# A change to a kernel

A Trainium2 kernel in Tile. Each change is traced through the code before it is run; then its result is given, and at the end why.

## The inputs

From the reference program:

~~~python
D_MODEL = 1024
BATCH = 1
SEQ = 1024
DEPTH = 1
DEC_BATCH = 8
DEC_SEQ = 8
PAST_LEN = 8192
PAGE_SIZE = 128
BRANCH_W = D_MODEL // 2
N_BRANCH = 3
N_POOL_GROUPS = 4
POOL_WINDOWS = (2, 4, 8, 16)
POOL_GROUP_W = BRANCH_W // N_POOL_GROUPS
POOL_BUF = max(POOL_WINDOWS) - 1
CONV_WIDTH = 31
CONV_BUF = CONV_WIDTH - 1
N_MEM = 256
N_XHEADS = 4
XHEAD_DIM = BRANCH_W // N_XHEADS
N_IN_SLICES = 7
IN_COLS = N_IN_SLICES * BRANCH_W + N_BRANCH * D_MODEL
EPS = 1e-6
kernel_name = "hybrid_pool_conv_memattn_decoder_step"
_drawn_inputs = setup_inputs
def setup_inputs(seed: int = 0) -> dict:
    key = jax.random.key(seed)
    ks = jax.random.split(key, 24)
    f = jnp.float32
    W = BRANCH_W
    nrm = lambda k, shape, s: jax.random.normal(k, shape, f) * s
    return {
        "x_prompt": nrm(ks[0], (BATCH, SEQ, D_MODEL), 1.0),
        "x_sample": nrm(ks[1], (DEC_BATCH, DEC_SEQ, D_MODEL), 1.0),
        "state_pool": nrm(ks[2], (DEPTH, DEC_BATCH, POOL_BUF, W), 1.0),
        "state_conv": nrm(ks[3], (DEPTH, DEC_BATCH, CONV_BUF, W), 0.5),
        "cache_mem_k": nrm(ks[4], (DEPTH, DEC_BATCH, N_MEM, N_XHEADS, XHEAD_DIM), 1.0),
        "cache_mem_v": nrm(ks[5], (DEPTH, DEC_BATCH, N_MEM, N_XHEADS, XHEAD_DIM), 1.0),
        "mem_prompt": nrm(ks[6], (BATCH, N_MEM, D_MODEL), 1.0),
        "norm_pre": 1.0 + nrm(ks[7], (DEPTH, D_MODEL), 0.05),
        "norm_post": 1.0 + nrm(ks[8], (DEPTH, D_MODEL), 0.05),
        "mem_norm": 1.0 + nrm(ks[9], (DEPTH, D_MODEL), 0.05),
        "w_mem_kv": nrm(ks[10], (DEPTH, D_MODEL, 2 * W), D_MODEL ** -0.5),
        "w_in": nrm(ks[11], (DEPTH, D_MODEL, IN_COLS), D_MODEL ** -0.5),
        "pool_w": nrm(ks[12], (DEPTH, N_POOL_GROUPS, POOL_GROUP_W, POOL_GROUP_W), POOL_GROUP_W ** -0.5),
        "pool_scale": 1.0 + nrm(ks[13], (DEPTH, W), 0.1),
        "conv_w": nrm(ks[14], (DEPTH, CONV_WIDTH, W), CONV_WIDTH ** -0.5),
        "conv_b": nrm(ks[15], (DEPTH, W), 0.02),
        "conv_ln_g": 1.0 + nrm(ks[16], (DEPTH, W), 0.05),
        "conv_ln_b": nrm(ks[17], (DEPTH, W), 0.02),
        "w_branch": nrm(ks[18], (DEPTH, N_BRANCH, W, D_MODEL), W ** -0.5),
        "w_out": nrm(ks[19], (DEPTH, D_MODEL, D_MODEL), D_MODEL ** -0.5),
    }
def setup_inputs(seed=0):
    import zlib
    import numpy as np
    out = dict(_drawn_inputs(seed))
    spreads = {}
    factors = {'conv_b': 3.39, 'conv_ln_b': 7.128}
    for name, (base, spread) in spreads.items():
        noise = np.random.default_rng([zlib.crc32(name.encode()), seed]).standard_normal(out[name].shape)
        drawn = base * np.exp(spread * noise) if base else spread * noise
        out[name] = __import__('jax').numpy.asarray(drawn.astype(out[name].dtype))
    for name, factor in factors.items():
        out[name] = (out[name] * factor).astype(out[name].dtype)
    return out
~~~

## The kernel

This version passes the check below. Parts that the changes do not touch are left out, as marked.

~~~python
import concourse.bass as bass
import concourse.tile as tile
from concourse import mybir
from concourse.masks import make_identity
from concourse._compat import with_exitstack
F32 = mybir.dt.float32
F16 = mybir.dt.float16
AF = mybir.ActivationFunctionType
ALU = mybir.AluOpType
AX = mybir.AxisListType
P = 128
D = 1024
KT = D // P
S = 1024
DB = 8
DS = 8
NS = DB * DS
T = S + NS
W = 512
WT = W // P
NMEM = 256
H = 4
HD = 128
WINS = (2, 4, 8, 16)
PB = 15
CW = 31
CB = CW - 1
EPS = 1e-6
TOK = [(0, 364), (364, 364), (728, 360)]
HALF = S // 2
NQ = 24
LN_AT = 39
LDPR = (9, 3)
NWS = 7
RATES = [(1.1, 2.2), (1, 1.4), (0.9, 1), (1, 1.2), (2.3, 1.4), (1.1, 1.8), (0.8, 0.9), (1.3, 0.2), (0.8, 1)]
CONV_PINNED = 1
WAIT = "wait"
WS = 16.0
GATE0 = 7 * W
@with_exitstack
def hybrid_layer_kernel(ctx, tc, i, o):
    nc = tc.nc
    cst = ctx.enter_context(tc.tile_pool(name="cst", bufs=1))
    sb = ctx.enter_context(tc.tile_pool(name="sb", bufs=1))
    psp = ctx.enter_context(tc.tile_pool(name="psp", bufs=4, space=bass.MemoryType.PSUM))
    cnt = [0]
    def nm(p):
        cnt[0] += 1
        return f"{p}{cnt[0]}"
    def pm():
        return psp.tile([P, 512], F32, tag="pm", bufs=4, name=nm("pm"))
    def pb():
        return psp.tile([P, 512], F32, tag="pb", bufs=4, name=nm("pb"))
    def Q(shape, dt=F32):
        return sb.tile(shape, dt, tag="Q", bufs=NQ, name=nm("q"))
    def half(shape=(P, HALF), dt=F32):
        return sb.tile(list(shape), dt, tag="half", bufs=5, name=nm("h"))
    def tiny(shape, dt=F32):
        return sb.tile(shape, dt, tag="tiny", bufs=24, name=nm("t"))
    def hilo(src, hi, lo, scale=1.0, eng=None):
        nc.scalar.activation(hi, src, AF.Copy, scale=scale)
        if isinstance(scale, float) and scale == 1.0:
            (eng or nc.vector).tensor_tensor(lo, src, hi, ALU.subtract)
        else:
            nc.vector.scalar_tensor_tensor(lo, src, scale, hi, ALU.mult, ALU.subtract)
    def mm3(out, wx, start=True, stop=True, partial=False, pinned=False):
        n = len(wx)
        for j, (wh, wl, xh, xl) in enumerate(wx):
            ins = nc.tensor.matmul(out, wh, xh, start=start and j == 0, stop=False, skip_group_check=partial)
            if pinned and j == 0:
                tc.keep_in_program_order(ins)
            nc.tensor.matmul(out, wh, xl, start=False, stop=False, skip_group_check=partial)
            nc.tensor.matmul(out, wl, xh, start=False, stop=stop and j == n - 1, skip_group_check=partial)
    jobs, rest = [], []
    conv_q = []
    def job_step():
        for queue in (jobs, rest):
            for _ in range(len(queue)):
                if not queue:
                    break
                g = queue.pop(0)
                try:
                    said = next(g)
                except StopIteration:
                    continue
                queue.insert(1, g)
                if said is not WAIT:
                    return
    def drain_jobs():
        while jobs or rest:
            job_step()
    ready = {}
    def until(what, bi):
        def f():
            while ready.get((what, bi), 0) < WT:
                job_step()
        return f
    def now(what, bi, n=1):
        ready[what, bi] = ready.get((what, bi), 0) + n
    def conv_step(n):
        for _ in range(min(n, len(conv_q))):
            conv_q.pop(0)()
    ident = cst.tile([P, P], F32, name="ident")
    make_identity(nc, ident)
    ones = cst.tile([P, P], F32, name="ones")
    nc.gpsimd.memset(ones, 1.0)
    meanw = cst.tile([P, P], F32, name="meanw")
    nc.gpsimd.memset(meanw, 1.0 / W)
    eps = cst.tile([P, 1], F32, name="eps")
    nc.gpsimd.memset(eps, EPS)
    nc.scalar.activation(tiny([P, 1]), eps, AF.Sqrt)
    def newton(s, v, shape, sc=1.0):
        p, n = shape
# ... lines 114 to 116 left out
        if n == 1:
            nc.vector.scalar_tensor_tensor(t, r, v, r, ALU.mult, ALU.mult)
        else:
            nc.vector.tensor_tensor(t, r, r, ALU.mult)
            nc.vector.tensor_tensor(t, t, v, ALU.mult)
        nc.vector.tensor_scalar(t, t, -0.5, 1.5, ALU.mult, ALU.add)
        nc.vector.scalar_tensor_tensor(r, r, sc, t, ALU.mult, ALU.mult)
        return r
    def rstd_of(ss, inv_n, sc=1.0):
        p, n = ss.shape
        s = tiny([P, n])[:p]
        nc.scalar.activation(s, ss, AF.Sqrt, scale=inv_n, bias=eps[:p])
        v = tiny([P, n])[:p]
        nc.vector.tensor_scalar(v, ss, inv_n, EPS, ALU.mult, ALU.add)
        return newton(s, v, (p, n), sc)
    def load(src, rows, eng=None):
        x = Q([P, D])
        (eng or nc.sync).dma_start(out=x[:rows], in_=src)
        return x[:rows]
    def rstds(xs):
        ss = tiny([P, len(xs)])[: xs[0].shape[0]]
        for t, x in enumerate(xs):
            nc.scalar.activation(junk[: x.shape[0]], x, AF.Square, accum_out=ss[:, t : t + 1])
        return rstd_of(ss, 1.0 / D)
    BO = cst.tile([P, 7, 2, 4, HALF], F16, name="BO")
    junk = BO[:, 6].rearrange("p a k n -> p (a k n)")[:, : 2 * D].bitcast(F32)
    xt = [load(i["x_prompt"][0, t * P : (t + 1) * P, :], P) for t in range(2)]
    gpr = half((8, P))
    nc.sync.dma_start(out=gpr, in_=i["norm_pre"].rearrange("a (r c) -> (a r) c", c=P))
    xt += [load(i["x_prompt"][0, t * P : (t + 1) * P, :], P) for t in range(2, 4)]
    raw0 = {}
    def new_ws():
        return sb.tile([P, 2, 4, P], F16, tag="ws", bufs=NWS, name=nm("ws"))
    def new_raw():
        return sb.tile([P, 4, 2 * P], F32, tag="raw", bufs=4, name=nm("raw"))
    def load_pair(kh, c0):
        raw = new_raw()
        src = i["w_in"][0, kh * HALF : (kh + 1) * HALF, c0 : c0 + 2 * P]
        nc.sync.dma_start(out=raw, in_=src.rearrange("(k p) c -> p k c", p=P))
        return raw
    FIRST = 3 * W
    xt += [load(i["x_prompt"][0, t * P : (t + 1) * P, :], P) for t in range(4, 8)]
    raw0 = [load_pair(kh, FIRST) for kh in range(2)]
    xt += [load(i["x_prompt"][0, t * P : (t + 1) * P, :], P) for t in range(8, 8)]
    xs = load(i["x_sample"].rearrange("b s d -> (b s) d"), NS)
    mems = [load(i["mem_prompt"][0, t * P : (t + 1) * P, :], P) for t in range(2)]
    par = half((P, P))
    rows = [("mem_norm", 8), ("pool_scale", 4), ("conv_b", 4), ("conv_ln_g", 4), ("conv_ln_b", 4)]
    r0 = 0
    for name, n in rows:
        nc.sync.dma_start(out=par[r0 : r0 + n, :], in_=i[name].rearrange("a (r c) -> (a r) c", c=P))
        r0 += n
    cwr = half((CW * WT, P))
    nc.sync.dma_start(out=cwr, in_=i["conv_w"].rearrange("a j (r c) -> (a j r) c", c=P))
    B11, B21, B22, T1, T2, T3, T4 = range(7)
    BS = cst.tile([P, 2, KT, NS], F16, name="BS")
    g_pre = cst.tile([P, KT], F32, name="g_pre")
    def scale_x(xs, r, act):
        for t, x in enumerate(xs):
            if act:
                nc.scalar.activation(x, x, AF.Copy, scale=r[:, t : t + 1])
            else:
                nc.vector.tensor_scalar(x, x, r[:, t : t + 1], None, ALU.mult)
    def flip(k, t, bank=pb):
        p = bank()
        for c, x in enumerate(xt[4 * t : 4 * t + 4]):
            nc.tensor.transpose(p[:, c * P : (c + 1) * P], x[:, k * P : (k + 1) * P], ident)
        return p, g_pre[:, k : k + 1]
    def bo(n, k):
        return BO[:, n, 0, k, :], BO[:, n, 1, k, :]
    sg0, mem = {}, {}
    def startup():
        p = pb()
        nc.tensor.transpose(p[:, :KT], gpr, ident[:KT, :KT])
        nc.vector.tensor_copy(g_pre, p[:, :KT])
        w0 = [new_ws() for _ in range(4)]
        hx = [Q([P, 2, HALF]) for _ in range(4)]
        def first_w(j):
            hilo(raw0[j // 2][:, :, (j % 2) * P : (j % 2 + 1) * P], w0[j][:, 0], w0[j][:, 1], WS)
        r = rstds(xt[0:4])
        ps = [flip(k, 0, pb if k < 4 else pm) for k in range(KT - 1)]
        dg = half()
        for t in range(4):
            nc.vector.tensor_scalar(dg[:, t * P : (t + 1) * P], ident, r[:, t : t + 1], None, ALU.mult)
        p = pm()
        for t in range(4):
            nc.tensor.matmul(p[:, t * P : (t + 1) * P], ones, dg[:, t * P : (t + 1) * P], start=True, stop=True)
        rb = half()
        nc.scalar.activation(rb, p, AF.Copy)
        ps.append(flip(KT - 1, 0))
        first_w(0)
        rs_ = []
        for k in range(KT):
            p, gk = ps[k]
            f = hx[k % 4][:, k // 4, :]
            nc.vector.scalar_tensor_tensor(f, p, gk, rb, ALU.mult, ALU.mult)
            hilo(f, *bo(B11 if k < 4 else B21, k % 4), eng=nc.gpsimd if k % 2 else None)
            if k == 2:
                first_w(2)
            if k in (3, 7):
                rs_.append(rstds(xt[k + 1 - k // 4 * 2 : k + 3 - k // 4 * 2]))
        xs_r = rstds([xs])
        mem["r"] = rstds(mems)
        sg0.update({r: Q([P, T]) for r in range(2)})
        def first(r, t0, ops):
            p = pm()
            for kh in range(2):
                w, n = w0[2 * kh + r], ops[kh]
                mm3(p, [(w[:, 0, k, :], w[:, 1, k, :], n(k)[0], n(k)[1]) for k in range(4)], kh == 0, kh == 1)
            nc.scalar.activation(sg0[r][:, t0 : t0 + HALF], p, AF.Sigmoid, scale=1.0 / WS)
        first(0, 0, [lambda k: bo(B11, k), lambda k: bo(B21, k)])
        scale_x(xt[4:6], rs_[0], True)
        scale_x(xt[6:8], rs_[1], False)
        first_w(1)
        first_w(3)
        b12 = [Q([P, 2, 2, HALF], F16) for _ in range(2)]
        tq = [Q([P, 2, HALF]) for _ in range(4)]
        def second_half(k):
            p, gk = flip(k, 1)
            nc.vector.scalar_tensor_tensor(tq[k][:, 0], p, gk, hx[k][:, 0], ALU.mult, ALU.subtract)
            hilo(p, b12[k // 2][:, 0, k % 2], b12[k // 2][:, 1, k % 2], gk)
            p, gk = flip(k + 4, 1)
            nc.vector.scalar_tensor_tensor(tq[k][:, 1], p, gk, tq[k][:, 0], ALU.mult, ALU.subtract)
            hilo(p, *bo(B22, k), gk)
            hilo(tq[k][:, 0], *bo(T1, k), eng=nc.gpsimd)
        second_half(0)
        yield
        first(1, 0, [lambda k: bo(B11, k), lambda k: bo(B21, k)])
        yield
        for k in range(1, 4):
            second_half(k)
            yield
        for k in range(4):
            hilo(tq[k][:, 1], *bo(T2, k))
        for r in range(2):
            first(r, HALF, [lambda k: (b12[k // 2][:, 0, k % 2], b12[k // 2][:, 1, k % 2]), lambda k: bo(B22, k)])
            for k in (2 * r, 2 * r + 1):
                t3, t4 = half(), half()
                nc.gpsimd.tensor_tensor(t3, tq[k][:, 1], hx[k][:, 0], ALU.subtract)
                nc.gpsimd.tensor_tensor(t4, hx[k][:, 1], tq[k][:, 1], ALU.subtract)
                hilo(t3, *bo(T3, k))
                hilo(t4, *bo(T4, k), eng=nc.gpsimd)
            if r:
                break
            nc.vector.tensor_scalar(xs, xs, xs_r, None, ALU.mult)
            p = pb()
            for k in range(KT):
                nc.tensor.transpose(p[:, k * NS : (k + 1) * NS], xs[:, k * P : (k + 1) * P], ident[:NS, :NS])
            hs_ = half()
            nc.vector.tensor_tensor(
                hs_.rearrange("p (k n) -> p k n", k=KT), p.rearrange("p (k n) -> p k n", k=KT),
                g_pre.unsqueeze(2).to_broadcast([P, KT, NS]), ALU.mult)
            hilo(hs_, BS[:, 0].rearrange("p k n -> p (k n)"), BS[:, 1].rearrange("p k n -> p (k n)"))
        p = pm()
        for r in range(2):
            for kh in range(2):
# ... lines 273 to 275 left out
    def mem_kv():
        memT = [Q([P, 2, KT // 2, NMEM], F16) for _ in range(2)]
        for t, m in enumerate(mems):
            nc.vector.tensor_scalar(m, m, mem["r"][:, t : t + 1], None, ALU.mult)
        def wload(hf, kp):
            raw = Q([P, 2, W])
            src = i["w_mem_kv"][0, kp * 2 * P : (kp + 1) * 2 * P, hf * W : (hf + 1) * W]
            nc.sync.dma_start(out=raw, in_=src.rearrange("(k p) c -> p k c", p=P))
            return raw
        yield
        for k in range(0, KT, 2):
            p = pb()
            for kk in range(2):
                for t, m in enumerate(mems):
# ... lines 290 to 297 left out
        for hf in range(2):
            pkv = [pb(), pb()]
            nxt = wload(hf, 0)
            for kp in range(4):
# ... lines 302 to 307 left out
                for kk in range(2):
                    k = 2 * kp + kk
                    for m in range(2):
                        sl = slice(m * P, (m + 1) * P)
                        mh, ml = (memT[k // 4][:, part, k % 4, sl] for part in range(2))
                        mm3(pkv[m], [(mh, ml, w[:, 0, kk], w[:, 1, kk])], start=k == 0, stop=k == KT - 1)
            kv = Q([P, 2, W])
            for m in range(2):
                nc.scalar.activation(kv[:, m, :], pkv[m], AF.Copy, scale=1.0 / WS)
            nc.sync.dma_start(out=o["mem_v" if hf else "mem_k"][0, 0].rearrange("(m p) h d -> p m (h d)", p=P), in_=kv)
            yield
            if hf:
# ... lines 320 to 322 left out
            for h in range(0, H, 2):
                p = pb()
                for a in range(2):
                    for m in range(2):
# ... lines 327 to 333 left out
    us = cst.tile([P, WT, DB, CB + DS], F32, name="us")
    es = cst.tile([P, WT, DB, PB + DS], F32, name="es")
    corr = cst.tile([P, WT, 16], F32, name="corr")
    pws = cst.tile([P, 2, WT, P], F16, name="pws")
    def states():
# ... lines 339 to 342 left out
        nc.sync.dma_start(out=stp, in_=i["state_pool"][0].rearrange("b r c -> (b r) c"))
        pwr = Q([P, WT, P])
        nc.sync.dma_start(out=pwr, in_=i["pool_w"][0].rearrange("g c d -> c g d"))
        yield
        for ch in range(WT):
            p = pb()
            for a in range(2):
                nc.tensor.transpose(p[:, a * 120 : (a + 1) * 120], stc[:, a, ch * P : (ch + 1) * P], ident[:120, :120])
            nc.scalar.activation(us[:, ch, :, :CB], p[:, :240].rearrange("p (b j) -> p b j", b=DB), AF.Copy)
            if ch % 2:
                yield
        p = pb()
        for g in range(WT):
            nc.tensor.transpose(p[:, g * 120 : (g + 1) * 120], stp[:, g * P : (g + 1) * P], ident[:120, :120])
        nc.scalar.activation(es[:, :, :, :PB], p[:, :480].rearrange("p (g b j) -> p g b j", g=WT, b=DB), AF.Copy)
        nc.gpsimd.memset(corr, 1.0)
        for g, win in enumerate(WINS):
# ... lines 360 to 368 left out
    def mm_op(out, w, n, start, stop, pinned=False):
        mm3(out, [(w[:, 0, k, :], w[:, 1, k, :], BO[:, n, 0, k, :], BO[:, n, 1, k, :]) for k in range(4)], start, stop, True, pinned)
    def mm_smp(out, w, kh, start, stop):
        mm3(out, [(w[:, 0, k, :], w[:, 1, k, :], BS[:, 0, 4 * kh + k, :], BS[:, 1, 4 * kh + k, :]) for k in range(4)], start, stop)
    early = {}
    def pair(c0, dest, block, smp, sc=1.0 / WS, src=None, late=False):
        v = {}
        def ldw(kh):
            def f():
                v["raw", kh] = load_pair(kh, c0)
            return f
        def A(r, kh):
            return src(r, kh) if src else v["raw", kh][:, :, r * P : (r + 1) * P]
        def sop(name, a, b, op):
            out = sb.tile([P, 4, P], F32, tag="sr", bufs=3, name=nm("sr"))
            v[name] = [out[:, k] for k in range(4)] if src else out
            for x, y, z in zip(v[name], a, b) if src else [(out, a, b)]:
                nc.gpsimd.tensor_tensor(x, y, z, op)
        def spl(name, what):
            w = v["w", name] = new_ws()
            if src:
                for k, x in enumerate(what()):
                    hilo(x, w[:, 0, k], w[:, 1, k], 1.0)
            else:
                hilo(what(), w[:, 0], w[:, 1], WS)
        def post(dst, ps, base):
            nc.vector.scalar_tensor_tensor(dst, ps, sc, base, ALU.mult, ALU.add)
        def prep_a11():
            spl("a11", lambda: A(0, 0))
        def prep0():
            if not ahead:
                prep_a11()
            sop("s1", A(1, 0), A(1, 1), ALU.add)
            sop("s2", v["s1"], A(0, 0), ALU.subtract)
        def prep1():
            spl("s1", lambda: v["s1"])
            sop("s4", A(0, 1), v["s2"], ALU.subtract)
        def prep2():
            spl("s2", lambda: v["s2"])
            sop("s3", A(0, 0), A(1, 0), ALU.subtract)
        def prep3():
            spl("a12", lambda: A(0, 1))
        def prep4():
            spl("s3", lambda: v["s3"])
        def prep5():
            spl("a22", lambda: A(1, 1))
            if smp:
                spl("a21", lambda: A(1, 0))
        def prep6():
            spl("s4", lambda: v["s4"])
        def kept(name, ps):
            v[name] = half()
            nc.scalar.activation(v[name], ps, AF.Copy, scale=sc)
        def m0():
            v["b"] = pm()
            mm_op(v["b"], v["w", "a11"], B11, True, False)
        def e0():
            kept("p1", v["b"])
        def m1():
            v["d"] = pm()
            mm_op(v["d"], v["w", "s1"], T1, True, False)
        def m2():
            mm_op(v["b"], v["w", "s2"], T2, False, False)
        def e2():
            kept("u2", v["b"])
        def m3():
            v["a"] = pm()
            mm_op(v["a"], v["w", "a12"], B21, True, True, bool(src) and not late)
        def e3():
            c = dest(0, 0)
            post(c, v["a"], v["p1"])
            block(0, 0, c, None)
        def m4():
            mm_op(v["b"], v["w", "s3"], T3, False, False)
        def e4():
            kept("u3", v["b"])
            c = dest(1, HALF)
            post(c, v["d"], v["u3"])
            block(1, HALF, c, None)
        def m5():
            if smp:
                v["s"] = pm()
                mm_smp(v["s"][:, :NS], v["w", "a11"], 0, True, False)
                mm_smp(v["s"][:, :NS], v["w", "a12"], 1, False, True)
                mm_smp(v["s"][:, NS : 2 * NS], v["w", "a22"], 1, True, False)
                mm_smp(v["s"][:, NS : 2 * NS], v["w", "a21"], 0, False, True)
            mm_op(v["b"], v["w", "a22"], T4, False, True)
        def e5():
            for r in range(2) if smp else ():
                smp(r, v["s"][:, r * NS : (r + 1) * NS])
            block(1, 0, v["b"], sc)
        def m6():
            mm_op(v["d"], v["w", "s4"], B22, False, True)
        def e6():
            c = dest(0, HALF)
            post(c, v["d"], v["u2"])
            block(0, HALF, c, None)
        ahead = not stages
        preps = [prep0, prep1, prep2, prep3, prep4, prep5, prep6]
        mms = [m0, m1, m2, m3, m4, m5, m6]
        evs = [e0, None, e2, e3, e4, e5, e6]
        loads = [] if src else [ldw(0), ldw(1)]
        if late:
            preps = [None, *preps[:5], lambda: (prep5(), prep6())]
        if ahead:
            early.update(
                load=[*loads], first=lambda: (prep_a11(), m0(), e0()),
                second=lambda: (prep3(), m3()))
            loads, preps[3], mms[0], evs[0], mms[3] = [], None, None, None, None
        for j in range(7):
            stages.append([loads if j == 0 else [], preps[j], mms[j], evs[j], [], *rate])
    def after(f):
        stages[-1][4].append(f)
    U, Y = [None] * WT, [None] * WT
    def logistic(dst, src, scale, near_exp):
        if near_exp:
            nc.scalar.activation(dst, src, AF.Tanh, scale=0.5 * scale)
            nc.vector.tensor_scalar(dst, dst, 0.5, 0.5, ALU.mult, ALU.add)
        else:
            nc.scalar.activation(dst, src, AF.Sigmoid, scale=scale)
    def sig_pair(c0, tiles, near_exp=False):
        def tile_of(r):
            if r not in tiles:
                tiles[r] = Q([P, T])
            return tiles[r]
        def dest(r, t0):
            return tile_of(r)[:, t0 : t0 + HALF]
        def block(r, t0, ap, scale):
            logistic(dest(r, t0), ap, scale or 1.0, near_exp)
        def smp(r, ap):
            logistic(tile_of(r)[:, S:], ap, 1.0 / WS, near_exp)
        pair(c0, dest, block, smp)
    def val_pair(ch0, sg):
        def dest(r, t0):
            ch = ch0 + r
            if U[ch] is None:
                U[ch] = Q([P, CB + S])
                nc.gpsimd.memset(U[ch][:, :CB], 0.0)
            return U[ch][:, CB + t0 : CB + t0 + HALF]
        def block(r, t0, ap, scale):
            g = sg[r][:, t0 : t0 + HALF]
            if scale:
                nc.vector.scalar_tensor_tensor(dest(r, t0), ap, scale, g, ALU.mult, ALU.mult)
            else:
                nc.gpsimd.tensor_tensor(ap, ap, g, ALU.mult)
        def smp(r, ap):
            v = lambda z: z.rearrange("p (b s) -> p b s", b=DB)
            nc.vector.scalar_tensor_tensor(us[:, ch0 + r, :, CB:], v(ap), 1.0 / WS, v(sg[r][:, S:]), ALU.mult, ALU.mult)
        pair(2 * W + ch0 * P, dest, block, smp)
    def conv_tap(ch, j):
        def f():
            if j == 0:
                Y[ch] = Q([P, T])
            wj = cw[:, ch, j : j + 1]
            acc, src = Y[ch][:, :S], U[ch][:, j : j + S]
            if j == 0:
                ins = nc.vector.tensor_scalar(acc, src, wj, c_b[:, ch : ch + 1], ALU.mult, ALU.add)
            else:
                ins = nc.vector.scalar_tensor_tensor(acc, src, wj, acc, ALU.mult, ALU.add)
            if CONV_PINNED:
                tc.keep_in_program_order(ins)
        return f
    def conv_samples(ch):
        for b0 in range(0, DB, 4):
            src = us[:, ch, b0 : b0 + 4, :DS]
            src = bass.AP(src.tensor, src.offset, [*src.ap, (1, CW)])
            pr = Q([P, 4, DS, CW])
            nc.gpsimd.tensor_tensor(pr, src, cw[:, ch, :].unsqueeze(1).unsqueeze(1).to_broadcast([P, 4, DS, CW]), ALU.mult)
            yield
            r = tiny2([P, NS])[:, : 4 * DS]
            nc.vector.tensor_reduce(r, pr.rearrange("p b s j -> p (b s) j"), AX.X, ALU.add)
            nc.vector.tensor_scalar(Y[ch][:, S + b0 * DS : S + (b0 + 4) * DS], r, c_b[:, ch : ch + 1], None, ALU.add)
    def tails(name, ch0, prompt, smp, n):
        tl = half((P, 2, 2 * P))
        p = pb()
        cps = []
        for r in range(2):
            c = tiny2([P, NS])
            nc.gpsimd.tensor_copy(c.rearrange("p (b s) -> p b s", b=DB), smp(ch0 + r))
            cps.append(c)
        yield
        for r in range(2):
            nc.tensor.transpose(p[:n, r * P : (r + 1) * P], prompt(ch0 + r), ident)
            nc.tensor.transpose(p[:NS, 256 + r * P : 256 + (r + 1) * P], cps[r], ident)
        nc.scalar.activation(tl[:n, 0, :], p[:n, :256], AF.Copy)
        nc.scalar.activation(tl[:NS, 1, :], p[:NS, 256:], AF.Copy)
        cs = slice(ch0 * P, (ch0 + 2) * P)
        nc.sync.dma_start(out=o[name + "_p"][0, 0, :, cs], in_=tl[:n, 0, :])
        nc.sync.dma_start(out=o[name + "_s"][0][:, n - DS :, cs], in_=tl[:NS, 1, :])
        yield
    def tiny2(shape, dt=F32):
        return sb.tile(shape, dt, tag="tiny2", bufs=2, name=nm("v"))
    def conv_pair(ch0):
        if ch0:
            sg = {}
            sig_pair(3 * W + ch0 * P, sg, True)
        else:
            sg = sg0
        val_pair(ch0, sg)
        def then():
            rest.append(tails("conv", ch0, lambda ch: U[ch][:, S:], lambda ch: us[:, ch, :, CB:], CB))
            for ch in (ch0, ch0 + 1):
                conv_q.extend(conv_tap(ch, j) for j in range(CW))
                conv_q.append(lambda ch=ch: rest.append(conv_samples(ch)))
        after(then)
    def silu_pair(c0, tiles, near_exp=False):
        x = {}
        def tile_of(r):
            if r not in tiles:
                tiles[r] = Q([P, T])
            return tiles[r]
        def dest(r, t0):
            x[r, t0] = half()
            return x[r, t0]
        def block(r, t0, ap, scale):
            d = tile_of(r)[:, t0 : t0 + HALF]
            logistic(d, ap, scale or 1.0, near_exp)
            if scale:
                nc.vector.scalar_tensor_tensor(d, ap, scale, d, ALU.mult, ALU.mult)
            else:
                nc.gpsimd.tensor_tensor(d, ap, d, ALU.mult)
        def smp(r, ap):
            d = tile_of(r)[:, S:]
            logistic(d, ap, 1.0 / WS, near_exp)
            nc.vector.scalar_tensor_tensor(d, ap, 1.0 / WS, d, ALU.mult, ALU.mult)
        pair(c0, dest, block, smp)
    X = [[None] * WT for _ in range(3)]
    qsc = HD**-0.5
    def q_pair(h0, q):
        def dest(r, t0):
            return half()
        def put(r, t0, n, ap, scale):
            if r not in q:
                q[r] = Q([P, 2, T], F16)
            hilo(ap, q[r][:, 0, t0 : t0 + n], q[r][:, 1, t0 : t0 + n], scale or 1.0, nc.gpsimd)
        def block(r, t0, ap, scale):
            put(r, t0, HALF, ap, scale)
        def smp(r, ap):
            put(r, S, NS, ap, qsc / WS)
        pair(5 * W + h0 * P, dest, block, smp, qsc / WS)
    def softmax_rows(pst, n, pr):
        nm_ = tiny([P, n])
        nc.vector.tensor_reduce(nm_, pst, AX.X, ALU.max, negate=True)
        sm = tiny([P, n])
        for a in range(n):
            nc.scalar.activation(pr[:, a, :], pst[:, a, :], AF.Exp, bias=nm_[:, a : a + 1], accum_out=sm[:, a : a + 1])
        rr = tiny([P, n])
        nc.vector.reciprocal(rr, sm)
        for a in range(n):
            nc.vector.tensor_scalar(pr[:, a, :], pr[:, a, :], rr[:, a : a + 1], None, ALU.mult)
    def head(h, q, sx):
        hs = slice(h * HD, (h + 1) * HD)
        for tg in range(2):
# ... lines 622 to 625 left out
            for tp in range(2):
                p = pb().rearrange("p (a m) -> p a m", a=2)
                for a in range(2):
                    tk = (tg * 4 + tp * 2 + a) * P
                    mm3(p[:, a, :], [(q[:, 0, tk : tk + P], q[:, 1, tk : tk + P], kT[:, 0, h, :], kT[:, 1, h, :])])
                softmax_rows(p, 2, prs[:, tp * 2 : tp * 2 + 2, :])
            yield
            pT = Q([P, 2, 2, HALF], F16)
            for c in range(2):
                p = pb()
                for tt in range(4):
                    nc.tensor.transpose(p[:, tt * P : (tt + 1) * P], prs[:, tt, c * P : (c + 1) * P], ident)
# ... lines 638 to 641 left out
            vS = mem["vS"]
            p = pb()
            mm3(p, [(vS[:, 0, c, hs], vS[:, 1, c, hs], pT[:, 0, c, :], pT[:, 1, c, :]) for c in range(2)])
            if X[2][h] is None:
                X[2][h] = Q([P, 2, T], F16)
            ts = slice(tg * HALF, (tg + 1) * HALF)
            xg = sx[h % 2][:, ts]
            nc.vector.tensor_tensor(xg, p, xg, ALU.mult)
# ... lines 650 to 654 left out
    sxs = cst.tile([P, H, NS], F32, name="sxs")
# ... lines 656 to 658 left out
        def then():
            if not qb:
                qb[0] = Q([P, 2, DB, H, H * DS], F16)
                nc.gpsimd.memset(qb[0], 0.0)
            for r in range(2):
                h = h0 + r
                for part in range(2):
                    nc.gpsimd.tensor_copy(
                        qb[0][:, part, :, h, h * DS : (h + 1) * DS], q[r][:, part, S:].rearrange("p (b s) -> p b s", b=DB))
                jobs.append(head(h, q[r], sx))
        after(then)
        silu_pair(6 * W + h0 * P, sx, True)
        def gates():
            sx["done"] = True
            for r in range(2):
                nc.gpsimd.tensor_copy(sxs[:, h0 + r, :], sx[r][:, S:])
        after(gates)
    def sample_attention():
        oS = pb()
        q = qb[0]
        def kload(b):
            kr = Q([P, 2, W])
            nc.sync.dma_start(out=kr, in_=i["cache_mem_k"][0, b].rearrange("(m p) h d -> p m (h d)", p=P))
            return kr
        def vload(b):
            vr = Q([P, 2, W])
            nc.sync.dma_start(out=vr, in_=i["cache_mem_v"][0, b].rearrange("(m p) h d -> p m (h d)", p=P))
            return vr
        kr = kload(0)
        for bg in range(2):
            sc = pb()
            for b4 in range(4):
                b = bg * 4 + b4
                nxt = kload(b + 1) if b4 < 3 else vload(bg * 4)
                kb = Q([P, 2, H, NMEM], F16)
                for hp in range(0, H, 2):
                    p = pb()
                    for a in range(2):
                        for m in range(2):
# ... lines 698 to 706 left out
            yield
            p = pb()
            for c in range(2):
                nc.tensor.transpose(p[:, c * P : (c + 1) * P], pr[:, 0, c * P : (c + 1) * P], ident)
            pT = half((P, 2, 2, P), F16)
            hilo(p[:, :256], *(pT[:, part].rearrange("p c t -> p (c t)") for part in range(2)))
            for b4 in range(4):
                b = bg * 4 + b4
                nxt = vload(b + 1) if b4 < 3 else (kload(bg * 4 + 4) if bg == 0 else None)
                vb = Q([P, 2, 2, W], F16)
                hilo(vr, vb[:, 0], vb[:, 1], eng=nc.gpsimd)
# ... lines 718 to 726 left out
        for h in range(H):
            hilo(sxs[:, h, :], X[2][h][:, 0, S:], X[2][h][:, 1, S:])
        now("samples", 2, WT)
        yield
    E = [None] * WT
    def pin_pair(g0):
        def dest(r, t0):
            g = g0 + r
            if E[g] is None:
                E[g] = Q([P, PB + S])
                nc.gpsimd.memset(E[g][:, :PB], 0.0)
            return E[g][:, PB + t0 : PB + t0 + HALF]
        def block(r, t0, ap, scale):
            if scale:
                nc.scalar.activation(dest(r, t0), ap, AF.Copy, scale=scale)
        def smp(r, ap):
            nc.scalar.activation(es[:, g0 + r, :, PB:], ap.rearrange("p (b s) -> p b s", b=DB), AF.Copy, scale=1.0 / WS)
        pair(g0 * P, dest, block, smp)
    def pool_groups(g0, sp):
        for r in range(2):
# ... lines 747 to 750 left out
            while wid < win:
                nx, nxs = Q([P, ne]), sb.tile([P, ns], F32, tag="esn", bufs=2, name=nm("esn"))
                f = 2 * wid - 1
                nc.gpsimd.tensor_tensor(nx[:, f:], cur[:, f:], cur[:, wid - 1 : wid - 1 + ne - f], ALU.add)
                nc.gpsimd.tensor_tensor(nxs[:, f:], cus[:, f:], cus[:, wid - 1 : wid - 1 + ns - f], ALU.add)
                cur, cus, wid = nx, nxs, 2 * wid
                yield
# ... lines 758 to 769 left out
            for t0, n in TOK:
                p = pb()
                ts = slice(t0, t0 + n)
                mm3(p[:, :n], [(pws[:, 0, g, :], pws[:, 1, g, :], mixd[:, 0, ts], mixd[:, 1, ts])])
# ... lines 774 to 779 left out
    def pool_pair(g0):
        sp = {}
        pin_pair(g0)
        def then():
            rest.append(tails("pool", g0, lambda g: E[g][:, S:], lambda g: es[:, g, :, PB:], PB))
            jobs.append(pool_groups(g0, sp))
        after(then)
        silu_pair(W + g0 * P, sp)
        after(lambda: sp.update(done=True))
    done = {}
    def layer_norm():
        blocks = [(0, HALF), (HALF, HALF), (S, NS)]
        ntt = S // P + 1
        var = cst.tile([P, ntt], F32, name="var")
        nc.vector.memset(var, 1.0)
        def chan_add(srcs, n):
            a, b = half(), half()
            nc.gpsimd.tensor_tensor(a[:, :n], srcs[0], srcs[1], ALU.add)
            nc.gpsimd.tensor_tensor(b[:, :n], srcs[2], srcs[3], ALU.add)
            nc.gpsimd.tensor_tensor(a[:, :n], a[:, :n], b[:, :n], ALU.add)
            return a
        for t0, n in blocks:
            ys = [Y[ch][:, t0 : t0 + n] for ch in range(WT)]
            a = chan_add(ys, n)
            yield
            yield
            p = pb()
            nc.tensor.matmul(p[:, :n], meanw, a[:, :n], start=True, stop=True)
            for y in ys:
                nc.vector.tensor_tensor(y, y, p[:, :n], ALU.subtract)
            yield
            acc = half()
            for ch, y in enumerate(ys):
                sq = acc if ch == 0 else half()
                nc.scalar.activation(sq[:, :n], y, AF.Square)
                if ch:
                    nc.gpsimd.tensor_tensor(acc[:, :n], acc[:, :n], sq[:, :n], ALU.add)
            yield
            yield
            p = pb()
            for c in range(0, n, P):
                m = min(P, n - c)
                tt = (t0 + c) // P
                nc.tensor.matmul(p[:m, tt : tt + 1], acc[:, c : c + m], ones[:, :1], start=True, stop=True)
            m, tt, nt = min(P, n), t0 // P, (n + P - 1) // P
            nc.vector.tensor_scalar(var[:m, tt : tt + nt], p[:m, tt : tt + nt], 1.0 / W, EPS, ALU.mult, ALU.add)
            yield
        sd = tiny([P, ntt])
# ... lines 828 to 831 left out
        for t0, n in blocks:
            p = pb()
            for c in range(0, n, P):
                m = min(P, n - c)
                tt = (t0 + c) // P
                dg = half()
                nc.vector.tensor_scalar(dg[:m, :m], ident[:m, :m], rs[:m, tt : tt + 1], None, ALU.mult)
                nc.tensor.matmul(p[:, c : c + m], ones[:m, :], dg[:m, :m], start=True, stop=True)
            for ch in range(WT):
                y = Y[ch][:, t0 : t0 + n]
                nc.vector.tensor_tensor(y, y, p[:, :n], ALU.mult)
            yield
        for ch in range(WT):
            y = Y[ch]
            for t0, n in blocks:
                yb = y[:, t0 : t0 + n]
                sg = half()
                nc.scalar.activation(sg[:, :n], yb, AF.Sigmoid, scale=ln_g[:, ch : ch + 1], bias=ln_b[:, ch : ch + 1])
                nc.vector.tensor_scalar(yb, yb, ln_g[:, ch : ch + 1], ln_b[:, ch : ch + 1], ALU.mult, ALU.add)
                nc.gpsimd.tensor_tensor(yb, yb, sg[:, :n], ALU.mult)
            yield
# ... lines 853 to 871 left out
    M = [None] * KT
    def merge(bi, first, last):
        for dp in range(KT // 2):
            sg = {}
            sig_pair(GATE0 + bi * D + dp * 2 * P, sg)
# ... lines 877 to 879 left out
            def ld(dp=dp, v=v):
                v["raw"] = new_raw()
                src = i["w_branch"][0, bi, :, dp * 2 * P : (dp + 1) * 2 * P]
                nc.sync.dma_start(out=v["raw"], in_=src.rearrange("(k p) c -> p k c", p=P))
            def prep(r, v=v):
                w = v[r] = new_ws()
                hilo(v["raw"][:, :, r * P : (r + 1) * P], w[:, 0], w[:, 1], WS)
            order = [(r, tn) for r in range(2) for tn in range(3)]
            if dp in (0, KT // 2 - 1):
                order = [(0, 0), (0, 1), (1, 0), (1, 1), (0, 2), (1, 2)]
            for nth, (r, tn) in enumerate(order):
                t0, n = TOK[tn]
                def mm(r=r, t0=t0, n=n, v=v, tn=tn):
                    p = v["p", r, tn] = pb()
                    w = v[r]
                    ts = slice(t0, t0 + n)
                    mm3(p[:, :n], [(w[:, 0, k, :], w[:, 1, k, :], X[bi][k][:, 0, ts], X[bi][k][:, 1, ts]) for k in range(WT)])
                def ev(r=r, t0=t0, n=n, v=v, tn=tn, d=dp * 2 + r, sg=sg):
                    p, g = v["p", r, tn][:, :n], sg[r][:, t0 : t0 + n]
                    nc.vector.scalar_tensor_tensor(g, p, 1.0 / WS, g, ALU.mult, ALU.mult)
                    if last and d >= KT - 2:
                        nc.vector.tensor_tensor(M[d][:, t0 : t0 + n], M[d][:, t0 : t0 + n], g, ALU.add)
                    elif tn == 2 and first:
                        M[d] = sg[r]
                    elif tn == 2:
                        nc.gpsimd.tensor_tensor(M[d], M[d], sg[r], ALU.add)
                pr = (lambda r=r, prep=prep: prep(r)) if tn == 0 else None
                stages.append([[ld] if nth == 0 else [], pr, mm, ev, [], *rate])
                if dp == 0 and nth == 3:
                    after(until("samples", bi))
# ... lines 910 to 920 left out
    def ln_start():
        conv_step(len(conv_q))
        drain_jobs()
        jobs.append(layer_norm())
    def after_ln():
        stages[-LN_AT][4].append(ln_start)
    for section, r in zip(sections, RATES):
        rate[:] = r
        section()
    last_pair = len(stages) - 13
    WO = [None] * KT
    gp = {}
    def wo_load(k):
        def f():
            WO[k] = Q([P, D]) if k < 4 else new_raw().rearrange("p a b -> p (a b)")
            nc.sync.dma_start(out=WO[k], in_=i["w_out"][0, k * P : (k + 1) * P, :])
        return f
    def wo_split(n, kh, ch):
        for k in range(4):
            hilo(WO[4 * kh + k][:, ch * HALF : (ch + 1) * HALF], *bo(n, k), WS)
    def wo_less(kh, ch, a, b):
        for k in range(4):
            x, y, z = (WO[4 * q + k][:, c * HALF : (c + 1) * HALF] for q, c in ((kh, ch), a, b))
            nc.gpsimd.tensor_tensor(x, y, z, ALU.subtract)
    for k in range(KT):
        stages[last_pair + (-3 + k if k < 4 else k - 4)][4].append(wo_load(k))
    for s, f in [
        (0, lambda: (wo_split(B11, 0, 0), wo_less(0, 1, (0, 1), (0, 0)))),
# ... lines 949 to 957 left out
    def x_of(tt):
        m = min(P, T - tt * P)
        x = Q([P, D])[:m]
        src = i["x_prompt"][0, tt * P : tt * P + m, :] if tt < S // P else i["x_sample"].rearrange("b s d -> (b s) d")
        nc.sync.dma_start(out=x, in_=src)
        return x
    xo = {}
    def load_x(*tts):
        def f():
            if not gp:
                gp[0] = Q([P, D])
                nc.sync.dma_start(out=gp[0], in_=i["norm_post"][0:1, :].to_broadcast([P, D]))
            for tt in tts:
                xo[tt] = x_of(tt)
        return f
    class Rows:
        def __init__(self, tt):
            self.tt, self.m, self.halves = tt, min(P, T - tt * P), 0
            self.y, self.ss = Q([P, D])[: self.m], tiny([P, 2])[: self.m]
        def part(self, hf_, ap, sc):
# ... lines 978 to 980 left out
            if self.halves == 2:
                st = tiny([P, 1])[:m]
                nc.vector.tensor_tensor(st, self.ss[:, 0:1], self.ss[:, 1:2], ALU.add)
            nc.vector.scalar_tensor_tensor(self.y[:, cs], ap, sc, gp[0][:m, cs], ALU.mult, ALU.mult)
            if self.halves < 2:
                return
            rr, tt = rstd_of(st, 1.0 / D), self.tt
            dst = o["y_p"][0, tt * P : tt * P + m, :] if tt < S // P else o["y_s"].rearrange("b s d -> (b s) d")
            for hf_ in range(2):
                cs = slice(hf_ * W, (hf_ + 1) * W)
                nc.vector.scalar_tensor_tensor(self.y[:, cs], self.y[:, cs], rr, xo[tt][:, cs], ALU.mult, ALU.add)
                nc.sync.dma_start(out=dst[:, cs], in_=self.y[:, cs])
    def out_pair(t):
        rows = {}
        def of(r):
            if r not in rows:
                rows[r] = Rows(t + 4 * r)
            return rows[r]
        def dest(r, c0):
            return of(r).y[:, c0 : c0 + HALF]
        def block(r, c0, ap, scale):
            of(r).part(c0 // HALF, ap, scale or 1.0)
        pair(None, dest, block, None, src=lambda r, kh: [
            M[4 * kh + k][:, (t + 4 * r) * P : (t + 4 * r + 1) * P] for k in range(4)], late=t == 0)
    smp_out = {}
    def samples_split():
        w = smp_out["x"] = new_ws().rearrange("p a k n -> p (a k n)").rearrange("p (a k n) -> p a k n", a=2, k=KT)
        for k in range(KT):
            hilo(M[k][:, S:], w[:, 0, k], w[:, 1, k])
    def samples_products():
        w = smp_out["x"]
        p = smp_out["p"] = pb()
        for d in range(KT):
            cs = slice(d % 4 * P, (d % 4 + 1) * P)
            ops = [(B11, 0), (B21, 1)] if d < 4 else [(B11, 0), (T1, 0), (B22, 1)]
            mm3(p[:, d * NS : (d + 1) * NS], [
                (BO[:, n, 0, k, cs], BO[:, n, 1, k, cs], w[:, 0, 4 * kh + k], w[:, 1, 4 * kh + k])
                for n, kh in ops for k in range(4)])
    def samples_out():
        ys = smp_out["y"] = half()
        nc.scalar.activation(ys, smp_out["p"], AF.Copy, scale=1.0 / WS)
    def samples_turn():
        rows = Rows(8)
        for hf_ in range(2):
            p = pb()
            for d in range(WT):
                c = (hf_ * WT + d) * NS
                nc.tensor.transpose(p[:NS, d * P : (d + 1) * P], smp_out["y"][:, c : c + NS], ident)
            rows.part(hf_, p[:NS], 1.0)
# ... lines 1030 to 1036 left out
    at = len(stages) - 29
# ... lines 1038 to 1047 left out
    for _ in start:
        pass
    pps = pb()
    nc.tensor.transpose(pps[:, :r0], par[:r0, :], ident[:r0, :r0])
    nc.tensor.transpose(pps[:, 128 : 128 + CW * WT], cwr, ident[: CW * WT, : CW * WT])
    parT = cst.tile([P, r0], F32, name="parT")
    nc.vector.tensor_copy(parT, pps[:, :r0])
    g_mem = parT[:, 0:8]
    p_sc, c_b, ln_g, ln_b = (parT[:, 8 + 4 * j : 12 + 4 * j] for j in range(4))
    psc = cst.tile([P, WT], F32, name="psc")
    nc.vector.tensor_scalar(psc, p_sc, 1.0 / WS, None, ALU.mult)
    cw = cst.tile([P, WT, CW], F32, name="cw")
    nc.vector.tensor_copy(cw.rearrange("p r j -> p j r"), pps[:, 128 : 128 + CW * WT].rearrange("p (j r) -> p j r", r=WT))
    jobs.append(states())
    jobs.append(mem_kv())
    LD, PR = LDPR
# ... lines 1064 to 1087 left out
_INS = ["x_prompt", "x_sample", "state_pool", "state_conv", "cache_mem_k", "cache_mem_v", "mem_prompt", "norm_pre",
        "norm_post", "mem_norm", "w_mem_kv", "w_in", "pool_w", "pool_scale", "conv_w", "conv_b", "conv_ln_g",
        "conv_ln_b", "w_branch", "w_out"]
_OUTS = [("y_p", (1, S, D)), ("y_s", (DB, DS, D)), ("pool_p", (1, 1, PB, W)), ("conv_p", (1, 1, CB, W)),
         ("mem_k", (1, 1, NMEM, H, HD)), ("mem_v", (1, 1, NMEM, H, HD)), ("pool_s", (1, DB, PB, W)),
         ("conv_s", (1, DB, CB, W))]
def kernel(**inputs):
# ... lines 1095 to 1097 left out
    nc = bacc.Bacc("TRN2", target_bir_lowering=False, num_devices=1, dynamic_dma_scratch_size=1024)
    arrays, ins, outs = {}, {}, {}
    for name in _INS:
        a = np.ascontiguousarray(inputs[name])
        arrays[f"in_{name}"] = a
        ins[name] = nc.dram_tensor(f"in_{name}", a.shape, mybir.dt.from_np(a.dtype), kind="ExternalInput").ap()
    for name, shape in _OUTS:
        outs[name] = nc.dram_tensor(f"out_{name}", shape, F32, kind="ExternalOutput").ap()
    with tile.TileContext(nc, schedule_with_timeline_sim=True) as tc:
        hybrid_layer_kernel(tc, ins, outs)
    r = run_bass_kernel_spmd(nc, [arrays], core_ids=[0])
    return tuple(r.results[0][f"out_{name}"] for name, _ in _OUTS)
~~~

## The check

Each version is built for the chip and then run in the instruction-level simulator with its race detector on. The run must end, and the outputs must be finite and agree with the reference within bounds. A version can fail by a data race, a semaphore race, a deadlock, NaN or inf, wrong values, a read of memory that it has not written, or a refusal by the build. The simulator fills memory that was never written with NaN and refuses most reads of bytes that still belong to an earlier tile. Tile gives a tile its slot at its first write; tiles of one tag take their slots in the order in which the code first writes them, while other ready work may be reordered; a deadlock over slots is found when the kernel is built.

## Change 1, to the kernel above

~~~diff
--- before.py
+++ after.py
@@ -29,10 +29,10 @@
 TOK = [(0, 364), (364, 364), (728, 360)]
 HALF = S // 2
 NQ = 24
-LN_AT = 39
+LN_AT = 16
 LDPR = (9, 3)
 NWS = 7
-RATES = [(1.1, 2.2), (1, 1.4), (0.9, 1), (1, 1.2), (2.3, 1.4), (1.1, 1.8), (0.8, 0.9), (1.3, 0.2), (0.8, 1)]
+RATES = [(0.9, 2.2), (0.9, 1.4), (0.9, 1), (0.9, 1.2), (0.8, 1.4), (0.6, 1.8), (0.72, 0.9), (0, 1.3), (0, 1)]
 CONV_PINNED = 1
 WAIT = "wait"
 WS = 16.0
@@ -48,9 +48,9 @@
         cnt[0] += 1
         return f"{p}{cnt[0]}"
     def pm():
-        return psp.tile([P, 512], F32, tag="pm", bufs=4, name=nm("pm"))
+        return psp.tile([P, 512], F32, tag="pm", bufs=3, name=nm("pm"))
     def pb():
-        return psp.tile([P, 512], F32, tag="pb", bufs=4, name=nm("pb"))
+        return psp.tile([P, 512], F32, tag="pb", bufs=3, name=nm("pb"))
     def Q(shape, dt=F32):
         return sb.tile(shape, dt, tag="Q", bufs=NQ, name=nm("q"))
     def half(shape=(P, HALF), dt=F32):
@@ -194,7 +194,9 @@
         def first_w(j):
             hilo(raw0[j // 2][:, :, (j % 2) * P : (j % 2 + 1) * P], w0[j][:, 0], w0[j][:, 1], WS)
         r = rstds(xt[0:4])
-        ps = [flip(k, 0, pb if k < 4 else pm) for k in range(KT - 1)]
+        wide = psp.tile([P, S], F32, tag="pc", bufs=1, name=nm("pc"))
+        banks = [pb, pb, pb, lambda: wide[:, :HALF], lambda: wide[:, HALF:], pm, pm]
+        ps = [flip(k, 0, banks[k]) for k in range(KT - 1)]
         dg = half()
         for t in range(4):
             nc.vector.tensor_scalar(dg[:, t * P : (t + 1) * P], ident, r[:, t : t + 1], None, ALU.mult)
@@ -479,7 +481,7 @@
             stages.append([loads if j == 0 else [], preps[j], mms[j], evs[j], [], *rate])
     def after(f):
         stages[-1][4].append(f)
-    U, Y = [None] * WT, [None] * WT
+    U, Y, conv_acc = [None] * WT, [None] * WT, {}
     def logistic(dst, src, scale, near_exp):
         if near_exp:
             nc.scalar.activation(dst, src, AF.Tanh, scale=0.5 * scale)
@@ -518,13 +520,16 @@
     def conv_tap(ch, j):
         def f():
             if j == 0:
-                Y[ch] = Q([P, T])
+                conv_acc[ch] = psp.tile([P, S], F32, tag="pc", bufs=1, name=nm("pc"))
             wj = cw[:, ch, j : j + 1]
-            acc, src = Y[ch][:, :S], U[ch][:, j : j + S]
+            acc, src = conv_acc[ch], U[ch][:, j : j + S]
             if j == 0:
                 ins = nc.vector.tensor_scalar(acc, src, wj, c_b[:, ch : ch + 1], ALU.mult, ALU.add)
+            elif j < CW - 1:
+                ins = nc.vector.scalar_tensor_tensor(acc, src, wj, acc, ALU.mult, ALU.add)
             else:
-                ins = nc.vector.scalar_tensor_tensor(acc, src, wj, acc, ALU.mult, ALU.add)
+                Y[ch] = Q([P, T])
+                ins = nc.vector.scalar_tensor_tensor(Y[ch][:, :S], src, wj, acc, ALU.mult, ALU.add)
             if CONV_PINNED:
                 tc.keep_in_program_order(ins)
         return f
~~~

### Trace

1. The diff in order.
 - `LN_AT` 39 to 16 moves the stage that holds `ln_start`.
 - `RATES` changes the two per-stage numbers of nine sections. The first of the pair is 0 in the last two.
 - `pm` goes from 4 to 3 PSUM slots, and `pb` from 4 to 3.
 - `startup`: a new tile `wide`, [128, 1024] F32, tag "pc", bufs 1. Flips 0-2 go to `pb`, 3-4 to the halves of `wide`, 5-6 to `pm`.
 - `conv_acc = {}` is added.
 - `conv_tap`: the accumulator becomes a "pc" PSUM tile. `Y[ch]` is now created and written by tap 30.

2. PSUM space. A "pm" or "pb" tile is 512*4 = 2048 bytes, one bank. "pc" is 1024*4 = 4096 bytes, two banks. 3 + 3 + 2 = 8 banks of 8, so 16 KiB per partition exactly. All three tags come from `psp`, and no other PSUM pool is printed. It fits with nothing to spare.

3. Startup flips. Does any transpose cross a bank? `wide[:, :HALF]` is bytes 0-2047 and `wide[:, HALF:]` is 2048-4095. In each, `flip` writes four blocks of 128 columns, ending at 512. Each matmul output therefore stays inside one bank, as the Trainium skill's PSUM page requires. The lambdas return slices, and `p[:, c * P : (c + 1) * P]` slices them again; the later vector read takes `p` of shape [128, 512]. Shapes agree.

4. Startup slots. First `pb` tile: the `gpr` transpose, released after `nc.vector.tensor_copy(g_pre, ...)`. Flips 0, 1 and 2 then need three "pb" slots: two free, one after that copy. Flips 5 and 6 take two "pm", and the broadcast `p = pm()` takes the third. `flip(KT - 1, 0)` is the next "pb" and needs flip 0's slot. Can that block? Flip 0 is released by the k=0 `scalar_tensor_tensor`, which needs `g_pre` and `rb`; `rb` is read from the third "pm", whose matmuls precede flip 7 on the TensorE queue. Nothing there depends on flip 7, so the queue moves on. `first(0, 0, ...)` takes the "pm" slot that `rb` has released.

5. Pair stages with three "pm". Live ranges: b from `m0` to `e5`, d from `m1` to `e6`, a from `m3` to `e3`, s from `m5` to `e5`. At `m3` b, d and a fill all three. At `m5` s needs a slot: a's last reader is `post(c, v["a"], v["p1"])` in `e3`, which needs `p1` from `e0` and `m3`'s product, neither later than `m5`. At the next pair's `m0`, the slots of b and s come back through `e5`, and d's through `e6`. `e5` reads products of `m5`, already issued. Even if evacuations are emitted a stage or two late, they do not depend on the waiting product. No cycle closes here.

6. The first pair is early: `first` runs `m0`, `second` runs `m3`, so b and a are held together. The remaining startup products use `p = pm()` one at a time, in the third slot. `m1` then takes the third for d, and `e3` frees a before s. Demand is three. Where `early` is called is left out. The output pairs have no `smp`, so they need b, d and a only.

7. "pb" with three. `mem_kv` holds `pkv = [pb(), pb()]` and leaves one for passing users: transposes, softmax rows, pool products. `sample_attention` writes `oS` (held to the end) in the value part of group 0; in group 1 `sc` is held and `p = pb()` cycles: three live. Can an interleaved merge tile wedge this? A merge tile is released by `ev`, which reads its own product and `sg`, and not a later "pb" tile; then `p` gets the slot. `tails` calls `pb()` before a yield, but its first write comes after it, so no slot is held across that yield. Both `mem_kv` and `sample_attention` together would hold more than three, but the second's exact lines are partly left out. The printed lines give no cycle.

8. Convolution operands. Tap 0: `tensor_scalar(acc, src, wj, c_b...)`, source SBUF, output F32 in PSUM. Taps 1-29: `src` in SBUF, `acc` in PSUM as the only PSUM tensor input, with a pointer scalar in SBUF. Tap 30: output `Y[ch][:, :S]` in SBUF, `acc` read from PSUM. The skill's PSUM page allows VectorE one PSUM tensor input and 4-byte writes; both hold. May 1024 F32 span two banks? The one-bank limit is stated for a matmul output; measured VectorE reads and writes carry into the next bank of the same partition. No GpSimd instruction names `conv_acc`.

9. Convolution by hand, `CW` = 31. Channel 0: tap 0 writes every element of the 1024, so no stale PSUM is read; tap 15 updates in place with exactly the same partition and offset; tap 30 creates `Y[0]` and writes it. The same 31 terms are summed in F32 in the same order. Channel 1's tap 0 needs the single "pc" slot, released by channel 0's tap 30, earlier on the same engine and pinned in code order. Channel 0 itself waits for `wide`'s readers, the k=3 and k=4 vector instructions in startup, which precede. `conv_q` is first in, first out and channel by channel, so two accumulators never overlap.

10. Who reads `Y` early? `conv_samples(ch)` writes `Y[ch][:, S + ...]`, and it enters `rest` by the lambda queued after tap 30, so `Y[ch]` exists by then. `layer_norm` reads all of `Y` only after `conv_step(len(conv_q))` and `drain_jobs()` in `ln_start`. Columns 0-1023 come from tap 30 and 1024-1087 from two sample blocks of 32. All is written.

11. Q slots. Could later convolution starve the 24? Formerly U and Y of one channel overlapped through 31 taps; now Y takes a slot only at tap 30, just before U's last reads finish. During a channel that is one Q fewer. Slower rates keep U longer, so the total against the left-out sections cannot be formed; the visible direction per channel is down.

12. Rates and `LN_AT`. With 0 in the last sections, are any taps lost? `ln_start` pops whatever is left. Does the later start make `drain_jobs` spin on a `WAIT`? Later means no fewer `done` flags are already set, as the flags that the jobs drained here wait for are set by stages. Does a merge read the normalized branch too early? `after(until("samples", bi))` shows the form of guard, which runs jobs until ready; the section order and the guard for this branch are left out. `stages[-LN_AT]` still precedes everything appended after `after_ln`.

13. Weighing. No certain fault is met. The riskiest new access is the in-place accumulator in the single two-bank "pc" slot, shared with the startup flips; it is closed by tap 0 overwriting it all and by tap 30 being its last reader before the next channel. The residue is slot pressure with three "pb" tiles and an unseen schedule, which would show as a deadlock at build. The forecast is a pass.

Verdict before the run: it passes the check (chance of passing: 79 in 100).

### Result

The version passed the check. It also gave the right result on a Trainium2 chip.

## Why change 1 passed

A near version deadlocked:

~~~text
DeadlockException: Deadlock detected!
Tile pb37_167 (needed by I-168, InstMatmult from kernel.py::183) is waiting for a slot of tag 'pb' of pool 'psp' (bufs=3); all of that tag's slots are held by pb34_152, pb35_157, pb36_162.
Tile pm42_192 (needed by I-193, InstMatmult from kernel.py::203) is waiting for a slot of tag 'pm' of pool 'psp' (bufs=3); all of that tag's slots are held by pm38_172, pm39_177, pm40_182.
Tile raw146_855 (needed by I-856, InstDMACopy from kernel.py::155) is waiting for a slot of tag 'raw' of pool 'sb' (bufs=4); all of that tag's slots are held by raw104_630, raw105_632, raw18_121, raw19_123.
[cut]
~~~

From that version to this one:

~~~diff
--- before.py
+++ after.py
@@ -195,5 +195,7 @@
             hilo(raw0[j // 2][:, :, (j % 2) * P : (j % 2 + 1) * P], w0[j][:, 0], w0[j][:, 1], WS)
         r = rstds(xt[0:4])
-        ps = [flip(k, 0, pb if k < 4 else pm) for k in range(KT - 1)]
+        wide = psp.tile([P, S], F32, tag="pc", bufs=1, name=nm("pc"))
+        banks = [pb, pb, pb, lambda: wide[:, :HALF], lambda: wide[:, HALF:], pm, pm]
+        ps = [flip(k, 0, banks[k]) for k in range(KT - 1)]
         dg = half()
         for t in range(4):
~~~

The place that could most easily break is startup. Seven flips of four transposes each, from `ps = [flip(k, 0, banks[k]) for k in range(KT - 1)]`, are held until `nc.vector.scalar_tensor_tensor(f, p, gk, rb, ALU.mult, ALU.mult)` reads them. That read needs `rb`, which is copied from one more "pm" tile. With three "pm" slots, flips may hold at most two when the broadcast is written. `banks` gives three flips to "pb", two to the halves of `wide`, two to "pm"; the broadcast gets the third "pm".

The near version kept `pb if k < 4 else pm`: four "pb" and three "pm" flips over three slots each. Its message shows pb37 waiting behind pb34, pb35, pb36, and pm42 behind pm38, pm39, pm40. By the name counter these are flip 3 and, with one `half()` named between, the broadcast. The broadcast waited for flips whose readers wait for `rb`: a cycle. The waiting raw146 is likely downstream. By the same counter `raw0` is raw11 and raw12, so raw18 and raw19 are not the tiles that `first_w` reads; the lines that load them before `startup` runs are left out.

The rule, that a first write waits until a slot of its tag is released, is the message's. In the kernel before the change, four slots per tag covered four "pb" flips, and three "pm" flips plus the broadcast.

The trace in hindsight. The forecast was right. Step 4 decided it: two "pm" flips, the broadcast in the third slot, and flip 7 not needed for `rb`. Recounted, this holds, as do the eight banks of step 2 and the 31 taps of step 9. One detail of step 1 is false: `RATES` does not change both numbers of nine sections. It changes the first number of eight sections and the second number of the eighth only, and the third pair, (0.9, 1), stays; the forecast did not rest on this. Step 13 named the accumulator as the riskiest access, while the near version broke at the startup flips that step 4 had closed. Steps 6, 7, 11 and 12 rested partly on left-out lines (where `early` is called, `sample_attention`, the Q total, the section order). The pass settles their doubt about a deadlock over "pm", "pb" or Q slots in this build. The stated chip run gave the right result as well.

To carry over. When a change lowers `bufs` on a PSUM tag, count the tiles of that tag held before their common reader can run, and include the tile from which that reader's other operand is made.
